# A change to a kernel

A Trainium2 kernel in raw Bass. Each change is traced through the code before it is run; then its result is given, and at the end why.

## The inputs

From the reference program:

~~~python
D_MODEL = 1024
BATCH = 1
SEQ = 256
DEPTH = 2
GRID_W = 64
CTX_LEN = 256
EPS = 1e-6
ROPE_BASE = 10000.0
QBLOCK = 128
N_MOD = 6
MLA_HEADS = 4
MLA_Q_RANK = 256
MLA_KV_RANK = 128
MLA_NOPE = 64
MLA_ROPE = 32
MLA_V = 64
MLA_SCALE = (MLA_NOPE + MLA_ROPE) ** -0.5
SWA_HEADS = 4
SWA_KV_HEADS = 2
SWA_HEAD_DIM = 64
SWA_WINDOW = 128
SWA_SCALE = SWA_HEAD_DIM ** -0.5
DIFF_HEADS = 4
DIFF_QK = 32
DIFF_V = 64
DIFF_SCALE = DIFF_QK ** -0.5
POOL_WINDOWS = (2, 4, 8, 16)
POOL_GROUP = 64
MIX_A = MLA_HEADS * MLA_V
MIX_B = SWA_HEADS * SWA_HEAD_DIM
MIX_C = DIFF_HEADS * DIFF_V
MIX_D = len(POOL_WINDOWS) * POOL_GROUP
D_MIX = MIX_A + MIX_B + MIX_C + MIX_D
IN_SIZES = (MLA_Q_RANK, MLA_KV_RANK, MLA_ROPE,
            SWA_HEADS * SWA_HEAD_DIM, SWA_KV_HEADS * SWA_HEAD_DIM, SWA_KV_HEADS * SWA_HEAD_DIM,
            2 * DIFF_HEADS * DIFF_QK, 2 * DIFF_HEADS * DIFF_QK, DIFF_HEADS * DIFF_V,
            MIX_D)
D_IN = sum(IN_SIZES)
N_EXPERT_GROUPS = 4
D_EXPERT = 512
def setup_inputs(seed: int = 0) -> dict:
    key = jax.random.key(seed)
    ks = jax.random.split(key, 24)
    f32 = jnp.float32
    def nrm(k, shape, scale):
        return jax.random.normal(k, shape, f32) * scale
    return {
        "x": nrm(ks[0], (BATCH, SEQ, D_MODEL), 1.0),
        "c": nrm(ks[1], (BATCH, D_MODEL), 1.0),
        "ctx": nrm(ks[2], (BATCH, CTX_LEN, D_MODEL), 1.0),
        "c_ctx": nrm(ks[3], (D_MODEL,), 1.0),
        "ada_w": nrm(ks[4], (DEPTH, D_MODEL, N_MOD * D_MODEL), 0.5 * D_MODEL ** -0.5),
        "ada_b": nrm(ks[5], (DEPTH, N_MOD * D_MODEL), 0.02),
        "norm_g": 1.0 + nrm(ks[6], (DEPTH, 4, D_MODEL), 0.05),
        "w_in": nrm(ks[7], (DEPTH, D_MODEL, D_IN), D_MODEL ** -0.5),
        "mla_q_gain": 1.0 + nrm(ks[8], (DEPTH, MLA_Q_RANK), 0.05),
        "mla_kv_gain": 1.0 + nrm(ks[9], (DEPTH, MLA_KV_RANK), 0.05),
        "mla_w_uq": nrm(ks[10], (DEPTH, MLA_Q_RANK, MLA_HEADS * (MLA_NOPE + MLA_ROPE)), MLA_Q_RANK ** -0.5),
        "mla_w_ukv": nrm(ks[11], (DEPTH, MLA_KV_RANK, MLA_HEADS * (MLA_NOPE + MLA_V)), MLA_KV_RANK ** -0.5),
        "swa_sink": nrm(ks[12], (DEPTH, SWA_HEADS), 0.5),
        "diff_lambda": nrm(ks[13], (DEPTH, 4, DIFF_QK), 0.1),
        "diff_subln": 1.0 + nrm(ks[14], (DEPTH, DIFF_V), 0.05),
        "pool_w": nrm(ks[15], (DEPTH, len(POOL_WINDOWS), POOL_GROUP, POOL_GROUP), POOL_GROUP ** -0.5),
        "pool_scale": 1.0 + nrm(ks[16], (DEPTH, MIX_D), 0.1),
        "w_out": nrm(ks[17], (DEPTH, D_MIX, D_MODEL), D_MIX ** -0.5),
        "router_gw": nrm(ks[18], (DEPTH, D_MODEL, N_EXPERT_GROUPS), D_MODEL ** -0.5),
        "router_gb": nrm(ks[19], (DEPTH, N_EXPERT_GROUPS), 0.01),
        "router_ew": nrm(ks[20], (DEPTH, D_MODEL, N_EXPERTS), D_MODEL ** -0.5),
        "router_eb": nrm(ks[21], (DEPTH, N_EXPERTS), 0.01),
        "exp_w_gu": nrm(ks[22], (DEPTH, N_EXPERTS, D_MODEL, 2 * D_EXPERT), D_MODEL ** -0.5),
        "exp_w_down": nrm(ks[23], (DEPTH, N_EXPERTS, D_EXPERT, D_MODEL), D_EXPERT ** -0.5),
    }
def setup_inputs(seed=0):
    import zlib
    import numpy as np
    out = dict(_drawn_inputs(seed))
    spreads = {}
    factors = {'mla_kv_gain': 8.0,
     'swa_sink': 64.0,
     'router_gb': 3.499,
     'diff_subln': 5.161,
     'router_eb': 5.585}
    for name, (base, spread) in spreads.items():
        noise = np.random.default_rng([zlib.crc32(name.encode()), seed]).standard_normal(out[name].shape)
        drawn = base * np.exp(spread * noise) if base else spread * noise
        out[name] = jnp.asarray(drawn.astype(out[name].dtype))
    for name, factor in factors.items():
        out[name] = (out[name] * factor).astype(out[name].dtype)
    return out
~~~

## The kernel

This version passes the check below. Parts that the changes do not touch are left out, as marked.

~~~python
import concourse.bass as bass
from concourse import mybir
from contextlib import ExitStack
import numpy as np
F32 = mybir.dt.float32
BF16 = mybir.dt.bfloat16
I32 = mybir.dt.int32
ALU = mybir.AluOpType
ACT = mybir.ActivationFunctionType
AX = mybir.AxisListType
ds = bass.ds
P = 128
D = 1024
KD = D // P
SEQ = 256
NTOK = 512
DEPTH = 2
GRID_W = 64
EPS = 1e-6
HEADS = 4
# ... lines 21 to 27 left out
N_EXP, N_GRP, PER_GRP, F_EXP = 16, 4, 4, 512
BLK = 32
MORE = NTOK // BLK - 1
QUADS = P // BLK
MAXBLK = (2 * NTOK + N_EXP * (BLK - 1)) // BLK
COLS = MAXBLK + 3
LAM_INIT = [0.8 - 0.6 * float(np.exp(-0.3 * L)) for L in range(DEPTH)]
# ... lines 35 to 58 left out
        row = np.repeat(np.arange(rows), GRID_W).astype(np.float32)
# ... lines 60 to 86 left out
    put("earlier", np.tile((np.arange(4)[None, :] < np.arange(4)[:, None]).reshape(1, 16), (P, 1)))
    for layer, tiles in ((0, 4), (1, 2)):
        put(f"within{layer}", np.tile(np.arange(16 * tiles) % tiles > 0, (P, 1)))
    put("count", np.tile(np.arange(64), (P, 1)))
    put("quad", np.arange(P)[:, None] // BLK)
    for layer, tiles in ((0, 4), (1, 2)):
# ... lines 93 to 103 left out
        self.sems, self.count, self.where, self.bank_of = {}, {}, {}, {}
    def sem(self, name):
        if name not in self.sems:
            self.sems[name] = self.ctx.enter_context(self.nc.semaphore(name))
        return self.sems[name]
    def mark(self, family, *keys, by=1):
        self.count[family] = self.count.get(family, 0) + by
        for key in keys:
            assert key not in self.where, key
            self.where[key] = (family, self.count[family])
        return self.sem(family), by
    def name(self, family, key):
        self.where[key] = (family, self.count[family])
    def at(self, *key):
        if self.known is None:
            return self.sem("unknown"), 1
        family, n = self.known.where[key]
        return self.sem(family), n
    def bank(self, *job):
        return (self.known or self).bank_of.get(job, 0)
def hybrid_block(nc, A, out, known=None):
    ctx = ExitStack()
    with ctx:
        M = Marks(nc, ctx, known)
        mark, at, sem = M.mark, M.at, M.sem
        def sb(name, shape, dt=F32):
            return ctx.enter_context(nc.sbuf_tensor(name, shape, dt))
# ... lines 131 to 133 left out
        y_rows = scratch("y_rows", (BLK * (MAXBLK + 1), D))
# ... lines 135 to 139 left out
        x_tok = sb("x_tok", [P, 4, D])
# ... lines 141 to 195 left out
        gate3_row = [part(extra, s * D, D) for s in range(2)]
        ya = [part(R1 if i < 2 else spare_w, i % 2 * 2 * D, D) for i in range(4)]
        yb = [part(R1 if i < 2 else spare_w, (i % 2 * 2 + 1) * D, D) for i in range(4)]
# ... lines 199 to 251 left out
        rs = sb("rs", [P, 40, 4])
        r4 = sb("r4", [P, 2, 4, 4])
        vals = sb("vals", [P, 2, 64])
        spos = sb("spos", [P, 8], I32)
# ... lines 256 to 273 left out
        tabs = [sb(f"tab{L}", [P, 64], I32) for L in range(DEPTH)]
        T_NB, T_START, T_CUM, T_TOTAL = 0, 16, 32, 48
        psum = ctx.enter_context(nc.psum_tensor("psum", [P, 8, 512], F32))
        RING, B_SUM, B_ADA = range(6), 6, 7
        B_ROWS, B_GU, B_TABLE, B_Y, B_OUT = 0, 1, 2, 3, range(4, 8)
        def C(name, rows_=P):
            a, b = CST[name]
            return cst[0:rows_, a:b]
# ... lines 282 to 286 left out
        def q_tokens(L):
            return NTOK if L == 0 else SEQ
        def streams_of(n):
            return [(lo, lo + SEQ) for lo in range(0, n, SEQ)]
        def tiles(L):
            return q_tokens(L) // P
# ... lines 293 to 323 left out
        for L in range(DEPTH):
# ... lines 325 to 367 left out
        def _(pe):
# ... lines 369 to 688 left out
                nc.tensor.matmul(t[:, 0:n], C("before"), chosen[:, 0:n], start=True, stop=False)
# ... lines 690 to 725 left out
                nc.tensor.matmul(t[:, 0:n], C("before"), chosen[:, 0:n], start=True, stop=False)
# ... lines 727 to 732 left out
            def slot_tables():
# ... lines 734 to 737 left out
                for i in range(4):
                    for a in range(QUADS):
# ... lines 740 to 742 left out
            def experts_last():
                L = 1
                gu_ps, y_ps = psum[:, B_GU, :], psum[:, B_Y, :]
                x_ready, act_ready, actT_ready = sem(f"x_ready{L}"), sem(f"act_ready{L}"), sem(f"actT_ready{L}")
                gu_done, y_done, y_copied = sem(f"gu_done{L}"), sem(f"y_done{L}"), sem(f"y_copied{L}")
                def gate_up(g, place, landed=None, in_extra=False):
                    pe.wait_ge(act_ready, g + 1)
                    pe.sem_inc(sem("pe_hold"), 1)
                    pe.wait_ge(x_ready, g + 1)
                    for k in range(KD):
                        w = w_extra if in_extra and k < 4 else w_gu[place][k // 4]
                        if landed is not None and k % 4 == 0:
                            pe.wait_ge(sem("w_extra" if in_extra and k < 4 else f"w_{('lo', 'hi')[k // 4]}{place}"), landed[k // 4])
                            pe.sem_inc(sem("pe_hold"), 1)
                        for j in range(QUADS):
# ... lines 758 to 762 left out
                def down(g, place):
                    pe.wait_ge(actT_ready, g + 1)
                    for b in range(4):
                        for j in range(QUADS):
# ... lines 767 to 773 stand in the diff
                    for tt in range(2):
# ... lines 775 to 781 stand in the diff
                    add_rows(g)
                    pe.wait_ge(sem(f"w_dn{place}"), landed[1])
                    pe.sem_inc(sem("pe_hold"), 1)
                    down(g, place)
                def expert(triple, place, first=False):
                    n_blocks = pe.value_load(tabs[L][0:1, ds(triple * 3 + (T_NB + place), 1)], min_val=1, max_val=MORE + 1)
                    start = pe.value_load(tabs[L][0:1, ds(triple * 3 + (T_START + place), 1)], min_val=0 if first else 1, max_val=MAXBLK)
# ... lines 789 to 806 left out
                for triple in range(2):
                    for place in range(3):
                        expert(triple, place, first=((triple, place) == (0, 0)))
                with pe.Fori(2, N_EXP // 3) as triple:
                    for place in range(3):
# ... lines 812 to 818 stand in the diff
                gu_ps, y_ps = psum[:, 1, :], psum[:, 3, :]
                x_ready, act_ready, actT_ready = sem(f"x_ready{L}"), sem(f"act_ready{L}"), sem(f"actT_ready{L}")
                gu_done, y_done, y_copied = sem(f"gu_done{L}"), sem(f"y_done{L}"), sem(f"y_copied{L}")
                def gate_up(g, place, landed=None, in_extra=False):
                    pe.wait_ge(act_ready, g + 1)
                    pe.sem_inc(sem("pe_hold"), 1)
                    pe.wait_ge(x_ready, g + 1)
                    for k in range(KD):
                        w = w_extra if in_extra and k < 4 else w_gu[place][k // 4]
                        if landed is not None and k % 4 == 0:
                            pe.wait_ge(sem("w_extra" if in_extra and k < 4 else f"w_{('lo', 'hi')[k // 4]}{place}"), landed[k // 4])
                            pe.sem_inc(sem("pe_hold"), 1)
                        for j in range(QUADS):
# ... lines 832 to 836 left out
                def down(g, place):
                    pe.wait_ge(y_copied, g + 1)
                    pe.sem_inc(sem("pe_hold"), 1)
                    pe.wait_ge(actT_ready, g + 1)
                    for b in range(4):
                        for j in range(QUADS):
# ... lines 843 to 846 left out
                def expert(triple, place, first=False):
                    before = L * uses(place)
                    n_blocks = pe.value_load(tabs[L][0:1, ds(triple * 3 + (T_NB + place), 1)], min_val=1, max_val=MORE + 1)
                    start = pe.value_load(tabs[L][0:1, ds(triple * 3 + (T_START + place), 1)], min_val=0, max_val=MAXBLK)
# ... lines 851 to 868 left out
                total = pe.value_load(tabs[L][0:1, T_TOTAL:T_TOTAL + 1], min_val=N_EXP, max_val=MAXBLK)
# ... lines 870 to 917 left out
        def small_weights(eng, L, S):
            for j in range(2):
                src = A["mla_w_uq"][L].rearrange("(j p) (h c) -> p j h c", p=P, h=HEADS)[:, j, :, :]
                for at_col, lo, hi in ((0, 0, MLA_NOPE), (2 * P, MLA_NOPE, MLA_QK)):
                    dst = w_uq[:, j, at_col:at_col + HEADS * (hi - lo)].rearrange("p (h c) -> p h c", h=HEADS)
# ... lines 923 to 926 left out
            if L:
                eng.memset(w_pool[:, :, :], 0.0)
                for j in range(2):
                    ins = eng.memset(up[j][:, :, :], 0.0)
# ... lines 931 to 940 left out
        def _(act):
# ... lines 942 to 989 left out
            def project(L):
# ... lines 991 to 1000 left out
                for g in range(4):
                    keys = [("read", "kr", L), ("tile", L, "kr")] if g == 3 else []
# ... lines 1003 to 1026 left out
                for j in range(2):
                    copy(S, dvs[L][:, 2 * j:2 * j + 2, :].rearrange("p t c -> p (t c)"), (f"dv{j}", L),
                         keys=[("v", L, "diff")] if j else [])
# ... lines 1030 to 1038 left out
            def latent_projections(L):
# ... lines 1040 to 1046 left out
                for j in range(2):
                    src = read(act, "qn", L, j)
                    for b in range(2):
                        keys = [("read", "qn", L, j)] if b else []
# ... lines 1051 to 1053 left out
                for j in range(2):
                    copy(S, vas[L][:, 2 * j:2 * j + 2, :].rearrange("p t c -> p (t c)"), ("va", L, j),
                         keys=[("v", L, "mla")] if j else [])
# ... lines 1057 to 1060 left out
            def mix(L):
# ... lines 1062 to 1064 left out
                def softmax(u):
# ... lines 1066 to 1073 left out
                    for v in range(2 if kind == "diff" else 1):
                        if v == 1 and U[u - 1][0] == "diff":
                            act.wait_ge(*at("prob", L, u - 1))
                        a((prob[u % (AHEAD + 1)] if v == 0 else prob2)[:, 0:nk], read(act, "s", L, u, v)[:, 0:nk], ACT.Exp,
                          bias=s_[:, v:v + 1], accum_out=s_[:, 2 + v:3 + v])\
# ... lines 1079 to 1122 left out
            def project_out(L):
# ... lines 1124 to 1126 left out
                def x_half(tt):
                    def src(half):
                        act.wait_ge(*at("x", L, 1, tt, half))
                        return x_tok[:, tt, half * 512:half * 512 + 512]
# ... lines 1131 to 1148 left out
            def route(L):
                S, nt = f"act_route{L}", tiles(L)
                act.wait_ge(*at("g_shift", L))
                a(r4[:, 1, 0:nt, :], r4[:, 0, 0:nt, :], ACT.Exp).then_inc(*mark(S, ("g_exp", L)))
                act.wait_ge(*at("top_diff", L))
                a(rs[:, 7, 0:nt], rs[:, 6, 0:nt], ACT.Exp).then_inc(*mark(S, ("top_exp", L)))
            def experts(L):
                gu_done, silu_ready = sem(f"gu_done{L}"), sem(f"silu_ready{L}")
                y_done, y_copied = sem(f"y_done{L}"), sem(f"y_copied{L}")
# ... lines 1158 to 1172 stand in the diff
                    act.sem_inc(sem(f"y_stored{place}{L}"), 8 * QUADS)
                act.sem_inc(y_copied, 1)
                total = act.value_load(tabs[L][0:1, T_TOTAL:T_TOTAL + 1], min_val=N_EXP, max_val=MAXBLK)
                silu(0)
                for g in range(1, 4):
                    silu(g)
                    y_out(g, g - 1)
                with act.Fori(1, total >> 2) as four:
                    for i in range(4):
                        g = four * 4 + i
                        silu(g)
                        y_out(g, (i + 3) % 4)
                for left in range(4):
                    with act.If(((total + (4 - left)) & 3) < 1):
                        for i in range(left):
                            silu((total >> 2) * 4 + i)
# ... lines 1189 to 1195 stand in the diff
                gu_done, silu_ready = sem(f"gu_done{L}"), sem(f"silu_ready{L}")
                y_done, y_copied = sem(f"y_done{L}"), sem(f"y_copied{L}")
                def silu(g):
                    act.wait_ge(gu_done, g + 1)
                    a(silu_g, psum[:, B_GU, 0:P], ACT.Silu).then_inc(silu_ready, 1)
                def y_out(n):
                    act.wait_ge(y_done, n)
                    act.wait_ge(sem("rows_added"), n)
                    a(y_sb[0], psum[:, B_Y, 0:256], ACT.Copy).then_inc(y_copied, 1)
                act.wait_ge(sem("banks_free"), 1)
                a(psum[:, 4:8, :].rearrange("p b c -> p (b c)"), C("earlier")[:, 0:1].to_broadcast([P, 2048]), ACT.Copy).then_inc(*mark("act_zero", ("banks_zero",)))
                act.wait_ge(*at("tab", L))
                act.sem_inc(sem("rows_added"), 1)
                total = act.value_load(tabs[L][0:1, T_TOTAL:T_TOTAL + 1], min_val=N_EXP, max_val=MAXBLK)
                silu(0)
                with act.Fori(1, total) as g:
                    y_out(g)
# ... lines 1213 to 1230 stand in the diff
                    act.wait_ge(*at("y_sum", L, tt))
                    a(yb[tt], ya[tt], ACT.Square, accum_out=rs[:, 20, tt:tt + 1]).then_inc(*mark(S, ("y_sq", L, tt)))
                    act.wait_ge(*at("y_sq", L, tt))
                    a(rs[:, 21, tt:tt + 1], rs[:, 20, tt:tt + 1], ACT.Ln, scale=1.0 / D, bias=C("eps")).then_inc(*mark(S, ("y_ln", L, tt)))
                    act.wait_ge(*at("y_ln", L, tt))
                    a(rs[:, 22, tt:tt + 1], rs[:, 21, tt:tt + 1], ACT.Exp, scale=-0.5).then_inc(*mark(S, ("y_rstd", L, tt)))
                for s in range(nt // 2):
                    for tt in (2 * s, 2 * s + 1):
                        y_stats(tt)
                    if L == 0:
                        for tt in (2 * s, 2 * s + 1):
                            act.wait_ge(*at("x", L, 2, tt))
                            norm_stats(1, tt, ya[tt])
                        modulate_combined(1, s)
            act.preload_act_table_set(LN_EXP)
            with nc.allow_non_contiguous_dma(reason="small vectors"):
                act.dma_start(c_sb[:, 0, :], A["c"].rearrange("o (p k) -> p (o k)", p=P)).then_inc(*mark("dma_c", by=16))
                act.dma_start(c_sb[:, 1, :], A["c_ctx"].rearrange("(p k) -> p k", p=P)).then_inc(*mark("dma_c", ("c",), by=16))
                lo, hi = CST["soon"]
                act.dma_start(cst[:, lo:hi], A["constants"][:, lo:hi]).then_inc(*mark("dma_soon", ("soon",), by=16))
                for i, (lo, src) in enumerate([
# ... lines 1252 to 1255 left out
                    act.dma_start(vec_rows[lo:lo + src.shape[0], :], src).then_inc(*mark("dma_vec", by=16))
                act.dma_start(bias_rows[0:96, :], A["ada_b"].rearrange("l (m p) -> (l m) p", p=P))\
                    .then_inc(*mark("dma_vec", ("vec_rows",), by=16))
# ... lines 1259 to 1304 left out
        def _(v):
            tt_, ts, stt = nc.vector.tensor_tensor, nc.vector.tensor_scalar, nc.vector.scalar_tensor_tensor
# ... lines 1307 to 1328 left out
            def ada_columns(S, L, r):
                t = read(v, "adaT", L, r).rearrange("p (q g c) -> p q g c", q=4, g=4)
                for q in range(4):
                    dst = mod[L][:, r * 16:(r + 1) * 16, :].rearrange("p (g q) s -> p q g s", q=4)[:, q, :, :]
                    b = ada_bT[:, L * 48 + r * 16:L * 48 + (r + 1) * 16].rearrange("p (g q) -> p q g", q=4)[:, q, :]
                    ins = tt_(dst, t[:, q, :, 0:2], b.unsqueeze(2).to_broadcast([P, 4, 2]), ALU.add)
# ... lines 1335 to 1346 left out
            def rope(S, L, name):
# ... lines 1348 to 1354 left out
                if name[:2] == "bq":
                    for b in range(2):
                        r = slice(64 * b, 64 * b + 64)
                        ins = tt_(bqz[L][r, 2 * b + int(name[2]), 0:SEQ], rope_c[i][r, :], rope_s[i][r, :], ALU.add)
# ... lines 1359 to 1379 left out
            def rope_late(S, L, name):
                rope(S, L, name)
                if name[:2] == "dq":
                    j, nq = int(name[2]), q_tokens(L)
                    v.wait_ge(*at("roped", L, name))
                    for c in (1, 2, 3, 0):
                        ins = ts(dqs[L][:, j, c, 0:SEQ], dqs[L][:, j, 0, 0:SEQ], C("quarter")[:, c:c + 1], None, ALU.mult)
# ... lines 1387 to 1496 left out
                def scale(tt):
                    v.wait_ge(*at("amp2_row", L, tt // 2))
                    v.wait_ge(*at(("x2", L, tt), "rstd"))
                    v.wait_ge(*at("x", L, 1, tt, 1))
                    dst, x_, amp_ = h_scaled[tt % 2], x_tok[:, tt, :], amp2_row
                    if L:
                        dst = h_last[tt].rearrange("p (k c) -> p c k", k=KD)
                        x_, amp_ = (y.rearrange("p (c k) -> p c k", k=KD) for y in (x_, amp_))
                    stt(dst, x_, rs[:, 36, tt:tt + 1], amp_, ALU.mult, ALU.mult)\
                        .then_inc(*mark(S, ("h_scaled", L, tt)))
# ... lines 1507 to 1542 left out
            def route(L):
                S, nt = f"v_route{L}", q_tokens(L) // P
                n = [0]
                def step(ins, *keys):
                    n[0] += 1
                    ins.then_inc(*mark(S, ("step", L, n[0]), *keys))
                    v.wait_ge(*at("step", L, n[0]))
# ... lines 1550 to 1608 left out
                step(nc.vector.tensor_copy(spos[:, 0:2 * nt].rearrange("p (w t) -> p w t", w=2), rs[:, 11:13, 0:nt]), ("spos", L))
                n2 = 2 * nt
                in_block, blocks = (place_hot, block_id) if L == 0 else (place_last, block_last)
# ... lines 1612 to 1628 left out
                for off, src in ((T_NB, nb32[:, 1:17]), (T_START, start32[:, 0:16]), (T_CUM, start32[:, 1:17]), (T_TOTAL, start32[:, 16:17])):
                    ins = ts(tabs[L][:, off:off + src.shape[1]], src, 1.0 / BLK, None, ALU.mult)
# ... lines 1631 to 1646 left out
                if L:
                    for which in range(2):
                        i = slice(which * nt, which * nt + nt)
                        ins = tt_(block_both[:, i, 1, :], block_last[:, i, :], rs[:, 9 + which, 0:nt].unsqueeze(2).to_broadcast([P, nt, COLS]), ALU.mult)
# ... lines 1651 to 1661 left out
            def experts_last():
# ... lines 1663 to 1665 left out
                def weigh_rows(g):
                    if not isinstance(g, int):
                        v.wait_ge(sem("rows_added"), g + 1)
                        v.sem_inc(sem("v_hold"), 1)
                    nc.vector.tensor_copy(slot_now.unsqueeze(1), slot_table[:, ds(g, 1), :]).then_inc(sem("slot_now"), 1)
                    v.wait_ge(sem("slot_now"), g + 1)
                    ts(hot_weight, C("tokens"), slot_now[:, 0:1], slot_now[:, 1:2], ALU.is_equal, ALU.mult).then_inc(sem("hot_weighted"), 1)
                def block(g):
                    v.wait_ge(silu_ready, g + 1)
                    v.sem_inc(sem("v_hold"), 1)
                    tt_(act_by_b, silu_g.rearrange("p (r b) -> p r b", b=4), psum[:, B_GU, P:2 * P].rearrange("p (r b) -> p r b", b=4), ALU.mult).then_inc(act_ready, 1)
                    if not isinstance(g, int):
                        v.wait_ge(y_done, g)
                        v.sem_inc(sem("v_hold"), 1)
# ... lines 1680 to 1684 left out
                total = v.value_load(tabs[L][0:1, T_TOTAL:T_TOTAL + 1], min_val=N_EXP, max_val=MAXBLK)
# ... lines 1686 to 1690 left out
                weigh_rows(0)
                with v.Fori(1, total) as g:
                    block(g)
                    weigh_rows(g)
# ... lines 1695 to 1707 stand in the diff
                def block(g, par):
                    v.wait_ge(sem(f"gathered{1 - par}{L}"), ((g + 1) >> 1) * 16 + 16)
                    v.sem_inc(sem("v_hold"), 1)
                    v.wait_ge(gu_done, g + 1)
                    x_turn(L, 1 - par)
                    v.wait_ge(silu_ready, g + 1)
                    tt_(act_by_b, silu_g.rearrange("p (r b) -> p r b", b=4), psum[:, 1, P:2 * P].rearrange("p (r b) -> p r b", b=4), ALU.mult).then_inc(act_ready, 1)
                    if not isinstance(g, int) or g:
                        v.wait_ge(y_done, g)
                        v.sem_inc(sem("v_hold"), 1)
                    v.wait_ge(act_ready, g + 2)
                    nc.vector.transpose(actT[:, :, :].rearrange("p b s -> p (b s)"), act_rows).then_inc(actT_ready, 1)
                    v.wait_ge(actT_ready, g + 1)
                total = v.value_load(tabs[L][0:1, T_TOTAL:T_TOTAL + 1], min_val=N_EXP, max_val=MAXBLK)
                block(0, 0)
                block(1, 1)
# ... lines 1724 to 1736 stand in the diff
                def add_to_x(tt):
                    v.wait_ge(*at("gate3_row", L, tt // 2))
                    v.wait_ge(*at("y_rstd", L, tt))
                    stt(ya[tt], ya[tt], rs[:, 22, tt:tt + 1], gate3_row[tt // 2], ALU.mult, ALU.mult).then_inc(*mark(S, ("y_norm", L, tt)))
                    v.wait_ge(*at("y_norm", L, tt))
                    dst = x_tok[:, tt, :] if L == 0 else ya[tt]
# ... lines 1743 to 1748 stand in the diff
                        add_to_x(tt)
                    if L == 0:
                        for tt in pair:
                            scale_rows(S, 1, tt, yb[tt])
            def scale_rows(S, L, tt, dst):
                v.wait_ge(*at("x_rstd", L, tt))
                ts(dst, x_tok[:, tt, :], rs[:, 29, tt:tt + 1], None, ALU.mult).then_inc(*mark(S, ("xs", L, tt)))
            def shared_rows():
# ... lines 1757 to 1762 left out
                for L in range(DEPTH):
                    ins = tt_(dlp[:, L, :, :], d[:, L, :, 0, :], d[:, L, :, 1, :], ALU.mult)
                ins.then_inc(*mark(S, ("lam_prod",)))
                v.wait_ge(*at("lam_prod"))
                red(dls[:, :], dlp[:, :, :, :].rearrange("p l a c -> p (l a) c"), AX.X, ALU.add).then_inc(*mark(S, ("lam_dots",)))
                v.wait_ge(*at("lam_exp"))
                for L in range(DEPTH):
                    ins = stt(neg_lam[:, L:L + 1], dlp[:, L, 1, 0:1], -LAM_INIT[L], dlp[:, L, 0, 0:1], ALU.add, ALU.subtract)
                ins.then_inc(*mark(S, ("neg_lam",)))
# ... lines 1772 to 1774 left out
            ts(c_t[:, :, :], c_t[:, :, :], 1.0, None, ALU.add).then_inc(*mark(S0, ("c1",)))
# ... lines 1776 to 1817 left out
        def _(g_):
            gt = nc.gpsimd.tensor_tensor
# ... lines 1820 to 1825 left out
            def cosines(L):
                S = f"g_rope{L}"
                order = ["kr", "bk", "bq0", "bq1", "qr", "dq0", "dk0", "dq1", "dk1"]
# ... lines 1829 to 1836 left out
            def pooling(L, j):
                S, ns = f"g_pool{L}", q_tokens(L) // SEQ
                n = [0]
                def step(ins, *keys):
                    n[0] += 1
                    ins.then_inc(*mark(S, ("pstep", L, j, n[0]), *keys))
                    g_.wait_ge(*at("pstep", L, j, n[0]))
# ... lines 1844 to 1860 left out
            def vectors(L):
# ... lines 1862 to 1872 left out
                for s in range(2):
                    gt(w_rta[:, s, :, :], w_rt[:, :, :], amp[L][:, 2, :, s].unsqueeze(2).to_broadcast([P, KD, 20]), ALU.mult)
                    ins = gt(w_rtb[:, :, s, :], w_rt[:, :, :], mod[L][:, 24:32, s].unsqueeze(2).to_broadcast([P, KD, 20]), ALU.mult)
# ... lines 1876 to 1882 left out
            def route(L):
                S, nt = f"g_route{L}", tiles(L)
# ... lines 1885 to 1890 left out
                for tt in range(nt - L):
# ... lines 1892 to 1895 left out
                    if L:
                        g_.wait_ge(*at("shift2_row", L, 0))
                        h_ = h_last[tt].rearrange("p (k c) -> p k c", k=KD)
                        gt(h_, h_, shift2_row.rearrange("p (c k) -> p k c", k=KD), ALU.add).then_inc(*mark(S, ("h_tile", L, tt)))
# ... lines 1900 to 1903 left out
                    dst = h_out.rearrange("p (a k r) -> p a r k", a=QUADS, k=KD)
                    gt(dst, h_scaled[tt % 2].rearrange("p (a r k) -> p a r k", k=KD, a=QUADS),
                       shift2_row.rearrange("p (a r k) -> p a r k", k=KD, a=QUADS), ALU.add).then_inc(*mark(S, ("h_tile", L, tt)))
                    g_.wait_ge(*at("h_tile", L, tt))
                    g_.dma_start(h_rows[L][tt * P:(tt + 1) * P, :], h_out).then_inc(*mark(f"dma_h{tt}", ("h_stored", L, tt), by=16))
                    if tt == 1 and nt > 2:
                        vector_row(L, ROW_SHIFT2, 1, shift2_row, "shift2_row")
            def experts_last():
                L = 1
                g_.wait_ge(*at("tab", L))
                total = g_.value_load(tabs[L][0:1, T_TOTAL:T_TOTAL + 1], min_val=N_EXP, max_val=MAXBLK)
# ... lines 1915 to 1922 stand in the diff
                for tt in range(tiles(L)):
                    g_.wait_ge(*at("h_stored", L, tt))
                g_.wait_ge(*at("slot0", L))
                def gather(g, par, made=False, column=None):
                    if made:
                        g_.sem_inc(col_ready, 1)
                    else:
                        nc.gpsimd.tensor_copy(slot_col[:, par:par + 1], slots[:, ds(g if column is None else column, 1)]).then_inc(col_ready, 1)
                        g_.wait_ge(col_ready, g + 1)
                        g_.sem_inc(sem("hold"), 1)
                    g_.indirect_dma_start(xg[par], None, h_parts, bass.IndirectOffsetOnAxis(ap=slot_col[:, par:par + 1], axis=0))\
                        .then_inc(sem(f"gathered{par}{L}"), 16)
                gather(0, 0, made=True)
                g_.wait_ge(*at("slots", L))
                gather(1, 1)
# ... lines 1938 to 1943 stand in the diff
                    gather(g + 2, i % 2, column=column)
                def store_half(n, place, row=None):
                    g_.wait_ge(sem(f"y_copied{L}"), n + 1)
                    g_.sem_inc(sem("hold"), 1)
                    for j in range(QUADS // 2, QUADS):
                        g_.dma_start(y_rows[ds((n if row is None else row) * BLK - BLK, BLK), j * 256:(j + 1) * 256], y_out_sb[place][BLK * j:BLK * j + BLK, :])\
                            .then_inc(sem(f"y_rest{place}{L}"), 16)
                for g in range(4):
                    next_gather(g, g)
                    if g >= 2:
                        store_half(g - 1, g - 2)
                with g_.Fori(1, (total + 1) >> 2) as four:
                    for i in range(4):
                        next_gather(four * 4 + i, i)
                        store_half(four * 4 + i - 1, (i + 2) % 4)
                fourth = g_.value_load(tabs[L][0:1, T_CUM + 3:T_CUM + 4], min_val=1, max_val=MAXBLK)
                g_.wait_ge(sem(f"lo_done{L}"), fourth)
                g_.sem_inc(sem("hold"), 1)
                for s in range(tiles(L) // 2):
                    vector_row(L, ROW_GATE3, s, gate3_row[s], "gate3_row")
                for left in range(4):
                    with g_.If(((total + (4 - left)) & 3) < 1):
                        if left in (1, 2):
                            for i in range(2):
                                next_gather((total >> 2) * 4 + i, i, column=total + (2 - left + i))
# ... lines 1969 to 1987 stand in the diff
                        small_weights(g_, 1, "dma_small1")
            g_.wait_ge(*at("staged", item_no[("in", 0, 3)]))
            lo, hi = CST["zeros"]
            for place in range(4):
                for half in range(2):
                    g_.dma_start(y_rows.rearrange("(p n) (h d) -> p n h d", p=P, h=2)[:, 3 * place:3 * place + 3, half, :],
                                 A["constants"][:, lo:hi].unsqueeze(1).to_broadcast([P, 3, D // 2])).then_inc(sem(f"y_rest{place}0"), 16)
# ... lines 1995 to 2007 left out
        def _(sp):
            def load(n):
                it = items[n]
                buf = buffers[n]
                if buf in buffers[:n] and it not in [("in", 1, i) for i in range(3)]:
                    last = max(i for i in range(n) if buffers[i] == buf)
                    sp.wait_ge(*at("used", last))
                dst = staged(it) if it[0] != "ada" else stage[buf].rearrange("p (k c) -> p k c", k=2)
                sp.dma_start(dst, stage_source(it)).then_inc(*mark(f"dma_stage{buf}", ("staged", n), by=16))
            DONE = {"lo": "lo_done", "hi": "gu_done", "dn": "y_done"}
            def load_piece(L, e, place, piece):
# ... lines 2019 to 2022 left out
                dst = pieces[place][piece].rearrange("p (k n) -> p k n", k=4)
# ... lines 2024 to 2028 left out
            for L in range(DEPTH):
                lo, hi = (1, n_stage0) if L == 0 else (n_stage0, len(items))
                if L:
# ... lines 2032 to 2038 left out
                    total = sp.value_load(tabs[L - 1][0:1, T_TOTAL:T_TOTAL + 1], min_val=N_EXP, max_val=MAXBLK)
# ... lines 2040 to 2049 left out
                last, per = len(units(L)) - 1, len(units(L)) // 3
# ... lines 2051 to 2127 left out
~~~

## The check

Each version is built for the chip and then run in the instruction-level simulator with its race detector on. The run must end, and the outputs must be finite and agree with the reference within bounds. A version can fail by a data race, a semaphore race, a deadlock, NaN or inf, wrong values, a read of memory that it has not written, or a refusal by the build. The simulator fills memory that was never written with NaN and refuses most reads of bytes that still belong to an earlier tile.

## Change 1, to the kernel above

~~~diff
--- before.py
+++ after.py
@@ -767,7 +767,7 @@
                             mm = nc.tensor.matmul(y_ps[BLK * j:BLK * j + BLK, 0:256], actT[:, b, :], w_dn[place][:, b, j * 256:(j + 1) * 256],
                                                   start=(b == 0), stop=(b == 3), skip_group_check=True)
                     mm.then_inc(y_done, 1)
-                def add_rows(count):
+                def add_rows(count, last=False):
                     pe.wait_ge(sem("hot_weighted"), count)
                     pe.sem_inc(sem("pe_hold"), 1)
                     pe.wait_ge(y_copied, count)
@@ -775,7 +775,10 @@
                         for j in range(QUADS):
                             mm = nc.tensor.matmul(psum[:, B_OUT[j], tt * 256:(tt + 1) * 256], hot_weight[BLK * j:BLK * j + BLK, tt * P:(tt + 1) * P],
                                                   y_sb[0][BLK * j:BLK * j + BLK, :], start=False, stop=True, skip_group_check=True)
-                    mm.then_inc(sem("rows_added"), 1)
+                        if last:
+                            mm.then_inc(*mark("pe_sums", ("sums", L, tt)))
+                    if not last:
+                        mm.then_inc(sem("rows_added"), 1)
                 def block(g, place, landed, in_extra=False):
                     gate_up(g, place, landed, in_extra)
                     select(g + 1)
@@ -812,7 +815,7 @@
                         expert(triple, place)
                 expert(N_EXP // 3, 0)
                 total = pe.value_load(tabs[L][0:1, T_TOTAL:T_TOTAL + 1], min_val=N_EXP, max_val=MAXBLK)
-                add_rows(total)
+                add_rows(total, last=True)
             def experts(L):
                 for bank in (1, 3):
                     pe.wait_ge(*at(*last_read[bank]))
@@ -1158,15 +1161,15 @@
                 def silu(g):
                     act.wait_ge(gu_done, g + 1)
                     a(silu_g, psum[:, 1, 0:P], ACT.Silu).then_inc(silu_ready, 1)
-                def y_out(n, place, row=None):
+                def y_out(n, place, row=None, last=False):
                     act.wait_ge(y_done, n)
                     for key in ("y_stored", "y_rest"):
                         act.wait_ge(sem(f"{key}{place}{L}"), ((n + 3) >> 2) * (8 * QUADS))
                     a(y_out_sb[place], psum[:, 3, 0:256], ACT.Copy).then_inc(y_copied, 1)
                     act.wait_ge(y_copied, n + 1)
-                    for j in range(QUADS // 2):
+                    for j in range(QUADS if last else QUADS // 2):
                         act.dma_start(y_rows[ds((n if row is None else row) * BLK - BLK, BLK), j * 256:(j + 1) * 256], y_out_sb[place][BLK * j:BLK * j + BLK, :])\
-                            .then_inc(sem(f"y_stored{place}{L}"), 16)
+                            .then_inc(sem(f"y_stored{place}{L}" if j < QUADS // 2 else f"y_last{L}"), 16)
                 act.wait_ge(*at("tab", L))
                 for place in range(4):
                     act.wait_ge(sem(f"y_rest{place}{L}"), 8 * QUADS)
@@ -1189,7 +1192,7 @@
                             y_out((total >> 2) * 4 + i, (i + 3) % 4, row=total - (left - i))
                         if left % 2:
                             silu(total)
-                        y_out(total, (left + 3) % 4)
+                        y_out(total, (left + 3) % 4, last=True)
                 act.sem_inc(sem("hold_act"), 1)
             def experts_last():
                 L = 1
@@ -1213,18 +1216,16 @@
                     silu(g)
                 act.preload_act_table_set(LN_EXP)
                 y_out(total)
-                act.wait_ge(sem("rows_added"), total + 1)
-                act.sem_inc(sem("hold_act"), 1)
             def combine_last():
                 S, L = "act_comb1", 1
                 for tt in range(2):
-                    sums = psum[:, 4:8, tt * 256:(tt + 1) * 256]
-                    ins = a(yb[tt].rearrange("p (j c) -> p j c", j=4), sums, ACT.Square, accum_out=rs[:, 20, tt:tt + 1])
-                ins.then_inc(*mark(S, ("y_sq", L)))
-                act.wait_ge(*at("y_sq", L))
-                a(rs[:, 21, 0:2], rs[:, 20, 0:2], ACT.Ln, scale=1.0 / D, bias=C("eps")).then_inc(*mark(S, ("y_ln", L)))
-                act.wait_ge(*at("y_ln", L))
-                a(rs[:, 22, 0:2], rs[:, 21, 0:2], ACT.Exp, scale=-0.5).then_inc(*mark(S, ("y_rstd", L)))
+                    act.wait_ge(*at("sums", L, tt))
+                    a(yb[tt].rearrange("p (j c) -> p j c", j=4), psum[:, 4:8, tt * 256:(tt + 1) * 256], ACT.Square, accum_out=rs[:, 20, tt:tt + 1])\
+                        .then_inc(*mark(S, ("y_sq", L, tt)))
+                    act.wait_ge(*at("y_sq", L, tt))
+                    a(rs[:, 21, tt:tt + 1], rs[:, 20, tt:tt + 1], ACT.Ln, scale=1.0 / D, bias=C("eps")).then_inc(*mark(S, ("y_ln", L, tt)))
+                    act.wait_ge(*at("y_ln", L, tt))
+                    a(rs[:, 22, tt:tt + 1], rs[:, 21, tt:tt + 1], ACT.Exp, scale=-0.5).then_inc(*mark(S, ("y_rstd", L, tt)))
             def combine(L):
                 S, nt = f"act_comb{L}", tiles(L)
                 def y_stats(tt):
@@ -1695,13 +1696,14 @@
             def combine_last():
                 S, L = "v_comb1", 1
                 v.wait_ge(*at("gate3_row", L, 0))
-                v.wait_ge(*at("y_rstd", L))
                 for tt in range(2):
-                    dst = ya[tt].rearrange("p (j c) -> p j c", j=4)
-                    stt(dst, psum[:, 4:8, tt * 256:(tt + 1) * 256], rs[:, 22, tt:tt + 1], gate3_row[0].rearrange("p (j c) -> p j c", j=4),
-                        ALU.mult, ALU.mult).then_inc(*mark(S, ("y_norm", L, tt)))
-                v.wait_ge(*at("y_norm", L, 1))
-                tt_(ya[1], ya[1], x_tok[:, 1, :], ALU.add).then_inc(*mark(S, ("x", L, 2, 1)))
+                    v.wait_ge(*at("sums", L, tt))
+                    tt_(ya[tt].rearrange("p (j c) -> p j c", j=4), psum[:, 4:8, tt * 256:(tt + 1) * 256],
+                        gate3_row[0].rearrange("p (j c) -> p j c", j=4), ALU.mult).then_inc(*mark(S, ("y_gated", L, tt)))
+                for tt in range(2):
+                    v.wait_ge(*at("y_gated", L, tt))
+                    v.wait_ge(*at("y_rstd", L, tt))
+                    stt(ya[tt], ya[tt], rs[:, 22, tt:tt + 1], x_tok[:, tt, :], ALU.mult, ALU.add).then_inc(*mark(S, ("x", L, 2, tt)))
             def experts(L):
                 x_ready, gu_done, silu_ready = sem(f"x_ready{L}"), sem(f"gu_done{L}"), sem(f"silu_ready{L}")
                 act_ready, actT_ready, y_done = sem(f"act_ready{L}"), sem(f"actT_ready{L}"), sem(f"y_done{L}")
@@ -1724,13 +1726,34 @@
                 with v.Fori(1, (total + 1) >> 1) as pair:
                     for par in range(2):
                         block(pair * 2 + par, par)
+                by_expert(L)
                 v.wait_ge(x_ready, ((total + 1) >> 1) * 2 + 1)
                 nc.vector.memset(rs[:, 31, 0:1], 0.0).then_inc(*mark(f"v_comb{L}", ("banks_out", L)))
+            def by_expert(L):
+                S, nt, n = f"v_order{L}", tiles(L), [0]
+                def step(ins, *keys):
+                    n[0] += 1
+                    ins.then_inc(*mark(S, ("order", L, n[0]), *keys))
+                    v.wait_ge(*at("order", L, n[0]))
+                def c_(i):
+                    return rs[:, i, 0:nt]
+                swap, keep = c_(30), c_(34)
+                step(tt_(c_(32), c_(11), c_(12), ALU.min))
+                step(tt_(c_(33), c_(11), c_(12), ALU.max))
+                step(nc.vector.tensor_copy(spos[:, 0:2 * nt].rearrange("p (w t) -> p w t", w=2), rs[:, 32:34, 0:nt]), ("spos_sorted", L))
+                step(tt_(swap, c_(11), c_(12), ALU.is_gt))
+                step(tt_(keep, c_(12), c_(11), ALU.is_gt))
+                for i, by_first, by_second in ((11, keep, swap), (32, swap, keep)):
+                    step(tt_(c_(i), c_(9), by_first, ALU.mult))
+                    step(tt_(c_(i + 1), c_(10), by_second, ALU.mult))
+                step(tt_(c_(9), c_(11), c_(12), ALU.add))
+                step(tt_(c_(10), c_(32), c_(33), ALU.add), ("weights_sorted", L))
             def combine(L):
                 S, nt = f"v_comb{L}", tiles(L)
-                def add(tt):
+                def scale(tt):
                     v.wait_ge(*at("ya", L, tt))
                     ts(ya[tt], ya[tt], rs[:, 9, tt:tt + 1], None, ALU.mult).then_inc(*mark(S, ("y1", L, tt)))
+                def add(tt):
                     v.wait_ge(*at("y1", L, tt))
                     v.wait_ge(*at("yb", L, tt))
                     stt(ya[tt], yb[tt], rs[:, 10, tt:tt + 1], ya[tt], ALU.mult, ALU.add).then_inc(*mark(S, ("y_sum", L, tt)))
@@ -1743,6 +1766,8 @@
                     tt_(dst, ya[tt], x_tok[:, tt, :], ALU.add).then_inc(*mark(S, ("x", L, 2, tt)))
                 for s in range(nt // 2):
                     pair = (2 * s, 2 * s + 1)
+                    for tt in pair:
+                        scale(tt)
                     for tt in pair:
                         add(tt)
                     for tt in pair:
@@ -1915,8 +1940,6 @@
                 g_.wait_ge(sem(f"lo_done{L}"), total)
                 g_.sem_inc(sem("hold"), 1)
                 vector_row(L, ROW_GATE3, 0, gate3_row[0], "gate3_row")
-                g_.wait_ge(*at("y_norm", L, 0))
-                gt(ya[0], ya[0], x_tok[:, 0, :], ALU.add).then_inc(*mark("g_out", ("x", L, 2, 0)))
             def experts(L):
                 x_ready, col_ready = sem(f"x_ready{L}"), sem(f"col_ready{L}")
                 h_parts = h_rows[L].rearrange("t (a c) -> (t a) c", a=QUADS)
@@ -1938,6 +1961,7 @@
                 g_.wait_ge(*at("tab", L))
                 total = g_.value_load(tabs[L][0:1, T_TOTAL:T_TOTAL + 1], min_val=N_EXP, max_val=MAXBLK)
                 pairs = (total + 1) >> 1
+                before_last = g_.value_load(tabs[L][0:1, T_CUM + N_EXP - 2:T_CUM + N_EXP - 1], min_val=N_EXP - 1, max_val=MAXBLK)
                 def next_gather(g, i, column=None):
                     g_.wait_ge(x_ready, g + 1)
                     g_.sem_inc(sem("hold"), 1)
@@ -1969,19 +1993,30 @@
                                 store_half((total >> 2) * 4 + i - 1, (i + 2) % 4, row=total - (left + 1 - i))
                         if left % 2 == 0:
                             store_half(total - 1, (left + 2) % 4)
-                        store_half(total, (left + 3) % 4)
                 for par in range(2):
                     g_.wait_ge(sem(f"gathered{par}{L}"), pairs * 16 + 16)
-                for place in range(4):
-                    for key in ("y_stored", "y_rest"):
-                        g_.wait_ge(sem(f"{key}{place}{L}"), ((total + (3 - place)) >> 2) * (8 * QUADS) + 8 * QUADS)
-                g_.sem_inc(sem("hold"), 1)
                 g_.wait_ge(*at("banks_out", L))
-                for tt in range(q_tokens(L) // P):
-                    for which, dst in ((0, ya[tt]), (1, yb[tt])):
-                        g_.indirect_dma_start(dst, None, y_rows,
-                                              bass.IndirectOffsetOnAxis(ap=spos[:, which * (q_tokens(L) // P) + tt:which * (q_tokens(L) // P) + tt + 1], axis=0))\
-                            .then_inc(*mark(f"dma_y{tt}{which}", ("yb" if which else "ya", L, tt), by=16))
+                g_.wait_ge(*at("spos_sorted", L))
+                def stored(key, blocks, less=0):
+                    for place in range(4):
+                        g_.wait_ge(sem(f"{key}{place}{L}"), ((blocks + (7 - less - place)) >> 2) * (8 * QUADS))
+                    g_.sem_inc(sem("hold"), 1)
+                def rows_of(which, tt):
+                    at_ = which * (q_tokens(L) // P) + tt
+                    g_.indirect_dma_start((ya, yb)[which][tt], None, y_rows, bass.IndirectOffsetOnAxis(ap=spos[:, at_:at_ + 1], axis=0))\
+                        .then_inc(*mark(f"dma_y{tt}{which}", ("yb" if which else "ya", L, tt), by=16))
+                stored("y_stored", before_last)
+                stored("y_rest", before_last)
+                for tt in range(2):
+                    rows_of(0, tt)
+                stored("y_stored", total)
+                stored("y_rest", total, less=1)
+                g_.wait_ge(sem(f"y_last{L}"), 8 * QUADS)
+                for tt in range(2):
+                    rows_of(1, tt)
+                for tt in range(2, 4):
+                    for which in range(2):
+                        rows_of(which, tt)
                 if L == 0:
                     g_.wait_ge(*at("x", 0, 2, 3))
                     with nc.allow_non_contiguous_dma(reason="small weights"):
~~~

### Trace

1. Hunks in diff order.
 - PE `add_rows(last=True)`: two marks `("sums", 1, tt)` on `pe_sums` replace the final `rows_added`. Banks 4 to 7.
 - ACT layer 0 `y_out(last=True)`: four stores. Quadrants 2 and 3 signal `y_last0`.
 - ACT layer 1: the `rows_added` total+1 wait is gone, and `combine_last` works per tt.
 - DVE `combine_last`: reads banks 4 to 7 after `sums`, no longer after `y_rstd`. It writes `ya`, and then `ya` again with x added.
 - DVE `by_expert`: sorts `spos` and rs rows 9 and 10, using rows 11, 12, 30, 32 to 34.
 - DVE `combine`: `scale` is split from `add`.
 - GpSimd: the add into `ya[0]` goes; `before_last` comes in; the last `store_half` goes; the gathers of `y_rows` are split.

2. Last block of layer 0. Exactly one `left` branch runs, the one with total & 3 == left, and it calls `y_out(total, (left + 3) % 4, last=True)`. j = 0 and 1 add 32 to `y_stored`. j = 2 and 3 add 32 to `y_last0`, and the wait asks for 8*QUADS = 32. The counts agree.

3. Counts in `stored`. Block n uses place (n-1)%4. Both keys start at 32, from the `sem_inc` and from the two zero-filling DMAs. For T blocks, place p holds 32*(1 + ((T+3-p)>>2)) = 32*((T+7-p)>>2). With T = 20, every place gives 32*6. `y_rest` has one block fewer: p=3 gives (20+6-3)>>2 = 5, the others 6, matching the missing half of block 20 at place 3. Can a later store fill an earlier wait? `y_out(n)` waits both keys to ((n+3)>>2)*32 before reusing the place, so each pair has landed first. These counts hold.

4. Is it sound to gather `which` 0 after `before_last`? T_CUM+14 is `start32[:, 15]`/BLK, the start of expert 15 in blocks, so blocks 1 to that count hold experts 0 to 14. A token's two experts differ, so its smaller slot lies below expert 15. The bytes are stored. The gathers may overlap a write of expert 15's rows in DRAM, though the real rows differ. Whether the detector takes the actual rows or the whole of `y_rows` is not in the printed lines.

5. `by_expert` arithmetic. Suppose slots 11=70, 12=40, weights 9=a, 10=b. Row 32=40, row 33=70; swap=1, keep=0. Row 11 = a*0, row 12 = b*1, row 32 = a*1, row 33 = b*0. Row 9 = b and row 10 = a, matching the sorted slots. Each `step` waits for its own instruction, and rows 11 and 12 are overwritten only after their last reads. Row 31 is written after it and row 29 is untouched. With slots 40 and 70 the result is a, b. Slots are distinct, so no tie.

6. GpSimd waits `spos_sorted` before using `spos`, and `banks_out` as well. DVE reaches `by_expert` after its blocks without needing a later GpSimd action, so no cycle shows. `scale` reads `ya` after its gather and `add` waits `y1` and `yb`. The allocation of `R1` is left out; the gathers into it still wait for the `gathered` counts and `banks_out`.

7. Layer 1 arithmetic. The old result was psum*rstd*gate + x. The new one is psum*gate in `ya`, then `ya`*rstd + x, which is the same. DVE waits `y_gated` before reading `ya` back. One PSUM tensor input plus one SBUF input is legal. `("x", 1, 2, 0)` now has a single writer, DVE, so the removed GpSimd add leaves no missing key.

8. PE against ACT in the output banks. In `add_rows(total, last=True)`, trip tt=0 writes `psum[:, B_OUT[j], 0:256]` for j = 0 to 3, banks 4, 5, 6 and 7, then `mm.then_inc(*mark("pe_sums", ("sums", L, tt)))` raises the count to 1. Trip tt=1 follows on PE with no wait and writes columns 256:512 of the same banks 4 to 7, on all 128 partitions. ACT does `act.wait_ge(*at("sums", L, tt))`, which needs 1, and then reads `psum[:, 4:8, 0:256]`. Does anything hold ACT until PE has finished tt=1? The old line `act.wait_ge(sem("rows_added"), total + 1)` did that and is removed. The preceding `y_out(total)` only feeds `y_copied`, which PE needed before either trip. No wait remains. Column ranges are disjoint, but the Trainium skill's page "PSUM — Partial Sum Buffer" states that a TensorE write and a ScalarE read on one bank × quadrant at once collide, at disjoint columns too.

9. ACT against DVE in the same banks. DVE waits `gate3_row`, ready once `lo_done` reaches total and the row is built, then `sums` at 1, and reads `psum[:, 4:8, 0:256]` through `tt_`. ACT's Square on that range waits for the same count. The old `v.wait_ge(*at("y_rstd", L))` placed DVE after every ACT read of these banks and is gone. Nothing now orders the two reads. The same page counts ScalarE read with VectorE read as a collision and asks for semaphores by bank × quadrant. At tt=1 the pair meets again: ACT may still be on either half while DVE reads the other.

10. Could timing keep them apart? After `sums` 1, PE still has four 256-column matmuls to run over banks 4 to 7, while ACT walks 1024 elements per partition from bank 4 on. DVE starts from the same count if its gate row is ready. Overlap is likely in both pairs, and no semaphore excludes it.

11. Weighing. The layer 0 counts, sorted weights and last stores come out right. The early gather beside expert 15's stores is a lesser doubt. The unordered accesses to banks 4 to 7 in steps 8 and 9 are the first fault expected: a PSUM bank conflict near the end of layer 1. The remaining uncertainty is whether the race check works by bank or by exact bytes; by bytes the columns are ordered and the values would agree.

Verdict before the run: it fails with a data race (chance of passing: 35 in 100).

### Result

The version failed with a data race.

~~~text
PsumBankConflict: PSUM bank conflict (core 0): DVE READ(psum) and the earlier PE WRITE(psum) both use PSUM bank 4, partitions 0-31, and nothing orders them: the earlier instruction is PE instruction #5003 and engine DVE is only synchronized with PE instructions through #5002.
Prior Instruction I-5216 :  PE Matmult out=[dt.float32@psum_set+2304:[[4096, 128], [1, 256]]] in=[dt.float32@lat_set:[[2048, 32], [1, 256]], dt.float32@lat_set+384:[[2048, 32], [1, 128]]] start_tensor_calc=False stop_tensor_calc=True tile_size=(32, 128) tile_position=(0, 0) 
Current Instruction I-8799 : DVE TensorTensor wait:S[pe_sums]>=1 out=[dt.float32@R1_set:[[4096, 128], [1, 1024]]] in=[dt.float32@psum_set+2048:[[4096, 128], [512, 4], [1, 256]], dt.float32@extra_set:[[4096, 128], [1, 1024]]] op=AluOpType.mult  update:S[v_comb1]++1
~~~

## Trying a fix

Steps 8 and 9 name two unordered pairs in banks 4 to 7; the message shows a third, DVE against PE. PE instruction #5003 writes at offset 2304, column 256 of bank 4: `add_rows` at tt=1, j=0. The DVE `tt_` for tt=0 reads columns 0:256 of all four banks after `pe_sums` >= 1, which covers PE only through #5002, the last tt=0 matmul. The line at fault is `v.wait_ge(*at("sums", L, tt))`; its ACT twin has the same slip. A repair must put every read after the tt=1 matmuls and the DVE reads after both Squares. Giving each tt its own banks would make different row tiles share a bank, so waits are the safer place. DVE still gates before `y_rstd` at tt=1.

~~~diff
--- before.py
+++ after.py
@@ -1220,5 +1220,5 @@
                 S, L = "act_comb1", 1
                 for tt in range(2):
-                    act.wait_ge(*at("sums", L, tt))
+                    act.wait_ge(*at("sums", L, 1))
                     a(yb[tt].rearrange("p (j c) -> p j c", j=4), psum[:, 4:8, tt * 256:(tt + 1) * 256], ACT.Square, accum_out=rs[:, 20, tt:tt + 1])\
                         .then_inc(*mark(S, ("y_sq", L, tt)))
@@ -1697,6 +1697,6 @@
                 S, L = "v_comb1", 1
                 v.wait_ge(*at("gate3_row", L, 0))
+                v.wait_ge(*at("y_sq", L, 1))
                 for tt in range(2):
-                    v.wait_ge(*at("sums", L, tt))
                     tt_(ya[tt].rearrange("p (j c) -> p j c", j=4), psum[:, 4:8, tt * 256:(tt + 1) * 256],
                         gate3_row[0].rearrange("p (j c) -> p j c", j=4), ALU.mult).then_inc(*mark(S, ("y_gated", L, tt)))
~~~

ACT now waits for `pe_sums` 2, after the last matmul, before its first Square. DVE waits for `y_sq` at tt=1, which follows both Squares and so every PE write; all three pairs are ordered. ACT waits for nothing from DVE in `combine_last`, so no cycle arises. The remaining risk is a second fault hidden behind this one, such as the early gather in layer 0 or a left-out reader of a changed key. Chance of passing: 87 in 100.

The patched version passed the check.

The run confirms that these waits remove the reported conflict; the patched version was not run on a chip. It gives up ACT's first Square beside PE's second trip, and DVE also sits through the tt=0 `Ln` and `Exp`; placing both Squares first would avoid that. "the DVE reads after both Squares" is not a must: DVE could read before ACT. Nor must every read follow the `tt` = 1 matmuls: PE could instead wait for the `tt` = 0 reads before its second trip. "before `y_rstd` at tt=1" is permitted, not enforced.

## Why change 1 failed

The deciding rule, stated by the Trainium skill's "PSUM — Partial Sum Buffer": accesses by two engines are kept apart by bank × quadrant, not by address, reads against reads included. Before the change, one `rows_added` increment after both trips held ACT, and `y_rstd` held DVE until ACT's reads were over. The page records errors and wrong reads for such meetings, so a run on a chip could end with an error and wrong values if they overlapped (not tried).

The trace in hindsight. The forecast before the run was right. Step 8 decided it: PE's `tt` = 1 trip runs unordered after `sums` reaches 1. It worked the case out against ACT, whereas the message names DVE, whose read at the same count step 9 quoted. The unordered ACT and DVE reads of step 9 are a real second hazard that no run reported; the patched version orders them through `y_sq`. The result settles step 11's doubt: the check goes by bank and partitions, not by exact bytes. Step 4's doubt about gathering beside expert 15's stores is settled for the simulator on these inputs, since the patched version keeps that code and passes. Step 6 rests on the left-out `R1` allocation, and step 10's overlap on estimated timing.

To carry over. When one completion signal over shared PSUM banks is split into one per column range, check that each access released by an earlier signal is ordered against every later write of the producer, and against every other engine's read or write, in the same bank and quadrant.
